# Vector-engine order of work in the final expert pair of the MoE loop: placement-matrix build against collection of the previous pair's output

A Trainium2 kernel in raw Bass, reviewed for correctness before it was run.

## The reference

~~~python
import math
import jax, jax.numpy as jnp
from jax import lax
import numpy as np
D_MODEL = 1024
BATCH = 1
SEQ = 256
DEPTH = 2
DEC_BATCH = 8
DEC_SEQ = 4
PAST_LEN = 2048
PAGE_SIZE = 128
A_WIDTH = D_MODEL
A_GROUPS = 8
A_GROUP_DIM = A_WIDTH // A_GROUPS
A_CHUNK = 128
R_HEADS = 4
R_QK_DIM = D_MODEL // R_HEADS
R_V_DIM = 2 * R_QK_DIM
R_QK_WIDTH = R_HEADS * R_QK_DIM
R_V_WIDTH = R_HEADS * R_V_DIM
R_CHUNK = 128
ROPE_BASE = 10000.0
IN_COLS = 2 * A_WIDTH + 2 * R_QK_WIDTH + 2 * R_V_WIDTH + 2 * D_MODEL
N_GROUPS = 4
EXPERTS_PER_GROUP = 8
N_EXPERTS = N_GROUPS * EXPERTS_PER_GROUP
TOP_K = 2
EXPERT_DIM = 256
EPS = 1e-6
kernel_name = "hybrid_gmlp_retention_hmoe_decode_step"
def rmsnorm(x, g):
    xf = x.astype(jnp.float32)
    y = xf * lax.rsqrt(jnp.mean(xf * xf, axis=-1, keepdims=True) + EPS)
    return (y * g.astype(jnp.float32)).astype(x.dtype)
def layernorm(x, g, b):
    xf = x.astype(jnp.float32)
    mu = jnp.mean(xf, axis=-1, keepdims=True)
    var = jnp.mean(jnp.square(xf - mu), axis=-1, keepdims=True)
    y = (xf - mu) * lax.rsqrt(var + EPS) * g.astype(jnp.float32) + b.astype(jnp.float32)
    return y.astype(x.dtype)
def head_groupnorm(y):
    mu = jnp.mean(y, axis=-1, keepdims=True)
    var = jnp.mean(jnp.square(y - mu), axis=-1, keepdims=True)
    return (y - mu) * lax.rsqrt(var + EPS)
def rotary(x, pos):
    half = x.shape[-1] // 2
    inv_freq = jnp.power(ROPE_BASE, -jnp.arange(half, dtype=jnp.float32) / half)
    ang = pos.astype(jnp.float32)[:, None] * inv_freq[None, :]
    cos = jnp.cos(ang)[None, :, None, :]
    sin = jnp.sin(ang)[None, :, None, :]
    xf = x.astype(jnp.float32)
    x1, x2 = xf[..., :half], xf[..., half:]
    return jnp.concatenate([x1 * cos - x2 * sin, x1 * sin + x2 * cos], axis=-1)
def chunk_spatial_gating(u, v, w_s, b_s):
    B, T, _ = v.shape
    t_pad = -(-T // A_CHUNK) * A_CHUNK
    vp = jnp.pad(v, ((0, 0), (0, t_pad - T), (0, 0)))
    n = t_pad // A_CHUNK
    vg = vp.reshape(B, n, A_CHUNK, A_GROUPS, A_GROUP_DIM)
    causal = jnp.tril(jnp.ones((A_CHUNK, A_CHUNK), dtype=bool))
    ws = jnp.where(causal[None], w_s, jnp.zeros_like(w_s))
    mixed = jnp.einsum("gts,bnsgc->bntgc", ws, vg) + b_s.T[None, None, :, :, None]
    mixed = mixed.reshape(B, t_pad, A_WIDTH)[:, :T]
    return u * mixed
def retention(q, k, v, r0, chunk):
    B, T, H, dk = q.shape
    dv = v.shape[-1]
    n = T // chunk
    log_g = jnp.log1p(-jnp.power(2.0, -5.0 - jnp.arange(H, dtype=jnp.float32)))
    idx = jnp.arange(chunk, dtype=jnp.float32)
    diff = idx[:, None] - idx[None, :]
    decay_mask = jnp.where(diff >= 0, jnp.exp(log_g[:, None, None] * jnp.maximum(diff, 0.0)), 0.0)
    xi = jnp.exp(log_g[:, None] * (idx + 1.0))
    zeta = jnp.exp(log_g[:, None] * (chunk - 1.0 - idx))
    chunk_decay = jnp.exp(log_g * chunk)
    def to_chunks(a):
        return a.astype(jnp.float32).reshape(B, n, chunk, H, a.shape[-1]).transpose(1, 0, 3, 2, 4)
    qc, kc, vc = to_chunks(q), to_chunks(k), to_chunks(v)
    def step(r, inp):
        qi, ki, vi = inp
        scores = jnp.einsum("bhtd,bhsd->bhts", qi, ki) * decay_mask[None]
        inner = jnp.einsum("bhts,bhse->bhte", scores, vi)
        cross = jnp.einsum("bhtd,bhde->bhte", qi, r) * xi[None, :, :, None]
        r_new = r * chunk_decay[None, :, None, None] + jnp.einsum("bhsd,bhse->bhde", ki * zeta[None, :, :, None], vi)
        return r_new, inner + cross
    r_final, out = lax.scan(step, r0.astype(jnp.float32), (qc, kc, vc))
    out = out.transpose(1, 0, 3, 2, 4).reshape(B, T, H, dv)
    return out, r_final
def token_mixing(h, pos, r0, p, l):
    B, T, _ = h.shape
    z = h @ p["w_in"][l]
    sizes = [A_WIDTH, A_WIDTH, R_QK_WIDTH, R_QK_WIDTH, R_V_WIDTH, R_V_WIDTH, D_MODEL, D_MODEL]
    u, v, q, k, vr, gr, ga, gb = jnp.split(z, np.cumsum(sizes)[:-1].tolist(), axis=-1)
    u = jax.nn.gelu(u)
    v = layernorm(jax.nn.gelu(v), p["ln_v_g"][l], p["ln_v_b"][l])
    a = chunk_spatial_gating(u, v, p["w_s"][l], p["b_s"][l])
    q = rotary(q.reshape(B, T, R_HEADS, R_QK_DIM), pos)
    k = rotary(k.reshape(B, T, R_HEADS, R_QK_DIM), pos) * (R_QK_DIM ** -0.5)
    vr = vr.reshape(B, T, R_HEADS, R_V_DIM)
    chunk = R_CHUNK if T % R_CHUNK == 0 else T
    y, r_new = retention(q, k, vr, r0, chunk)
    y = head_groupnorm(y).reshape(B, T, R_V_WIDTH).astype(h.dtype)
    b = jax.nn.silu(gr) * y
    merged = jax.nn.sigmoid(ga) * (a @ p["w_a_out"][l]) + jax.nn.sigmoid(gb) * (b @ p["w_b_out"][l])
    return merged @ p["w_o"][l], r_new.astype(r0.dtype), v
def hier_moe(h, p, l):
    B, T, D = h.shape
    N = B * T
    x = h.reshape(N, D)
    g_logits = (x @ p["w_router_group"][l] + p["b_router_group"][l]).astype(jnp.float32)
    g_prob = jax.nn.softmax(g_logits, axis=-1)
    g_w, g_idx = lax.top_k(g_prob, 1)
    e_logits = (x @ p["w_router_expert"][l] + p["b_router_expert"][l]).astype(jnp.float32)
    e_logits = e_logits.reshape(N, N_GROUPS, EXPERTS_PER_GROUP)
    sel = jnp.broadcast_to(g_idx[:, :, None], (N, 1, EXPERTS_PER_GROUP))
    e_in = jnp.take_along_axis(e_logits, sel, axis=1)[:, 0]
    e_val, e_idx = lax.top_k(e_in, TOP_K)
    e_w = jax.nn.softmax(e_val, axis=-1) * g_w
    expert_id = g_idx * EXPERTS_PER_GROUP + e_idx
    combine = jnp.sum(jax.nn.one_hot(expert_id, N_EXPERTS, dtype=jnp.float32) * e_w[..., None], axis=1)
    gate = jnp.einsum("nd,edf->nef", x, p["w_gate"][l])
    up = jnp.einsum("nd,edf->nef", x, p["w_up"][l])
    hid = jax.nn.silu(gate) * up * combine[..., None].astype(x.dtype)
    out = jnp.einsum("nef,efd->nd", hid, p["w_down"][l])
    return out.reshape(B, T, D)
def run_trunk(x, c, pos, r_init, p):
    r_out, v_out = [], []
    silu_c = jax.nn.silu(c)
    for l in range(DEPTH):
        mod = silu_c @ p["w_mod"][l] + p["b_mod"][l]
        sh1, sc1, gt1, sh2, sc2, gt2 = jnp.split(mod[:, None, :], 6, axis=-1)
        h = rmsnorm(x, p["norm1_g"][l]) * (1.0 + sc1) + sh1
        if r_init is None:
            r0 = jnp.zeros((x.shape[0], R_HEADS, R_QK_DIM, R_V_DIM), jnp.float32)
        else:
            r0 = r_init[l]
        mix, r_new, v_rows = token_mixing(h, pos, r0, p, l)
        x = x + gt1 * mix
        h = rmsnorm(x, p["norm2_g"][l]) * (1.0 + sc2) + sh2
        x = x + gt2 * hier_moe(h, p, l)
        r_out.append(r_new)
        v_out.append(v_rows)
    return rmsnorm(x, p["final_g"]), jnp.stack(r_out), jnp.stack(v_out)
def setup_inputs(seed: int = 0) -> dict:
    key = jax.random.key(seed)
    ks = jax.random.split(key, 24)
    nrm = jax.random.normal
    D = D_MODEL
    f32 = jnp.float32
    return {
        "x_prompt": nrm(ks[0], (BATCH, SEQ, D), f32),
        "x_sample": nrm(ks[1], (DEC_BATCH, DEC_SEQ, D), f32),
        "state_ret": 0.05 * nrm(ks[2], (DEPTH, DEC_BATCH, R_HEADS, R_QK_DIM, R_V_DIM), f32),
        "c_prompt": nrm(ks[3], (BATCH, D), f32),
        "c_sample": nrm(ks[4], (DEC_BATCH, D), f32),
        "w_mod": 0.5 * D ** -0.5 * nrm(ks[5], (DEPTH, D, 6 * D), f32),
        "b_mod": 0.02 * nrm(ks[6], (DEPTH, 6 * D), f32),
        "norm1_g": 1.0 + 0.02 * nrm(ks[7], (DEPTH, D), f32),
        "w_in": D ** -0.5 * nrm(ks[8], (DEPTH, D, IN_COLS), f32),
        "ln_v_g": 1.0 + 0.02 * nrm(ks[9], (DEPTH, A_WIDTH), f32),
        "ln_v_b": 0.02 * nrm(ks[10], (DEPTH, A_WIDTH), f32),
        "w_s": A_CHUNK ** -0.5 * nrm(ks[11], (DEPTH, A_GROUPS, A_CHUNK, A_CHUNK), f32),
        "b_s": 1.0 + 0.02 * nrm(ks[12], (DEPTH, A_GROUPS, A_CHUNK), f32),
        "w_a_out": A_WIDTH ** -0.5 * nrm(ks[13], (DEPTH, A_WIDTH, D), f32),
        "w_b_out": R_V_WIDTH ** -0.5 * nrm(ks[14], (DEPTH, R_V_WIDTH, D), f32),
        "w_o": D ** -0.5 * nrm(ks[15], (DEPTH, D, D), f32),
        "norm2_g": 1.0 + 0.02 * nrm(ks[16], (DEPTH, D), f32),
        "w_router_group": D ** -0.5 * nrm(ks[17], (DEPTH, D, N_GROUPS), f32),
        "b_router_group": 0.01 * nrm(ks[18], (DEPTH, N_GROUPS), f32),
        "w_router_expert": D ** -0.5 * nrm(ks[19], (DEPTH, D, N_EXPERTS), f32),
        "b_router_expert": 0.01 * nrm(ks[20], (DEPTH, N_EXPERTS), f32),
        "w_gate": D ** -0.5 * nrm(ks[21], (DEPTH, N_EXPERTS, D, EXPERT_DIM), f32),
        "w_up": D ** -0.5 * nrm(ks[22], (DEPTH, N_EXPERTS, D, EXPERT_DIM), f32),
        "w_down": EXPERT_DIM ** -0.5 * nrm(ks[23], (DEPTH, N_EXPERTS, EXPERT_DIM, D), f32),
        "final_g": 1.0 + 0.02 * nrm(jax.random.fold_in(key, 99), (D,), f32),
    }
def reference(x_prompt, x_sample, state_ret, c_prompt, c_sample, w_mod, b_mod, norm1_g, w_in,
              ln_v_g, ln_v_b, w_s, b_s, w_a_out, w_b_out, w_o, norm2_g, w_router_group,
              b_router_group, w_router_expert, b_router_expert, w_gate, w_up, w_down, final_g):
    p = dict(w_mod=w_mod, b_mod=b_mod, norm1_g=norm1_g, w_in=w_in, ln_v_g=ln_v_g, ln_v_b=ln_v_b,
             w_s=w_s, b_s=b_s, w_a_out=w_a_out, w_b_out=w_b_out, w_o=w_o, norm2_g=norm2_g,
             w_router_group=w_router_group, b_router_group=b_router_group,
             w_router_expert=w_router_expert, b_router_expert=b_router_expert,
             w_gate=w_gate, w_up=w_up, w_down=w_down, final_g=final_g)
    pos_prompt = jnp.arange(x_prompt.shape[1], dtype=jnp.int32)
    pos_sample = PAST_LEN + jnp.arange(x_sample.shape[1], dtype=jnp.int32)
    y_prompt, state_ret_prompt, _ = run_trunk(x_prompt, c_prompt, pos_prompt, None, p)
    y_sample, state_ret_sample, state_chunk_v_sample = run_trunk(x_sample, c_sample, pos_sample, state_ret, p)
    return (y_prompt, y_sample, state_ret_prompt, state_ret_sample, state_chunk_v_sample)
_drawn_inputs = setup_inputs
def setup_inputs(seed=0):
    import zlib
    import numpy as np
    out = dict(_drawn_inputs(seed))
    spreads = {}
    factors = {'ln_v_g': 2.761,
     'ln_v_b': 2.86,
     'b_s': 7.474,
     'norm2_g': 3.329,
     'b_router_group': 8.0,
     'b_router_expert': 6.963,
     'final_g': 2.856}
    for name, (base, spread) in spreads.items():
        noise = np.random.default_rng([zlib.crc32(name.encode()), seed]).standard_normal(out[name].shape)
        drawn = base * np.exp(spread * noise) if base else spread * noise
        out[name] = __import__('jax').numpy.asarray(drawn.astype(out[name].dtype))
    for name, factor in factors.items():
        out[name] = (out[name] * factor).astype(out[name].dtype)
    return out
~~~

## The kernel before

This version passed the check below.

Parts that the change does not touch are left out, as marked.

~~~python
import math
from contextlib import ExitStack
import numpy as np
import concourse.bass as bass
from concourse import mybir
D = 1024
SEQ = 256
DEPTH = 2
NB, NT = 8, 4
NS = NB * NT
TOK = SEQ + NS
PAST = 2048
P = 128
KT = D // P
HEADS, DK, DV = 4, 256, 512
QKW, VW = HEADS * DK, HEADS * DV
GROUPS, PER_GROUP, FE = 4, 8, 256
NE = GROUPS * PER_GROUP
ROWS = 1 + NB
EPS = 1e-6
SLOT = 4096
RING = 4
CAP = 64
OCAP = 128
PACK = 2 * TOK
HGW = PACK + OCAP
SORTED = -(-PACK // P)
PAIRS = NE // 2
NOVER = (2 * TOK) // (CAP + 1)
MODS = 12
SLOT_STEPS = (
# ... lines 32 to 35 left out
SLOT_OF = {s: n for n, s in enumerate(SLOT_STEPS)}
TOKEN_SLOTS = len(SLOT_STEPS)
MOE_SLOTS = NE // 2 * 3
LAYER_SLOTS = TOKEN_SLOTS + MOE_SLOTS
AHEAD = 6
LATE_FINAL = [(1, 2, 3), (1, 2, 3)]
# ... lines 42 to 76 left out
STEPS = [layer_steps(l) for l in range(DEPTH)]
LAST_MODS = [[("mod", (1, i)) for i in range(4, AHEAD)], []]
GROUPS_OF_MODS = {
# ... lines 80 to 87 left out
FOLD_OF = {m: (l, name, n) for (l, name), group in GROUPS_OF_MODS.items() for n, m in enumerate(group)}
YBANK = 7
RIDE = P + NS
SEVEN_KINDS = ("u", "ga", "a", "q", "k", "vr", "gr")
SEVEN_TILES = ["m1", "m3", "c11", "m5", "m6", "m7", "m4"]
# ... lines 93 to 95 left out
SEVEN_AT = {s: n for n, s in enumerate((l, s) for l in range(DEPTH) for s in STEPS[l] if seven(s))}
BENT_AT = {s: n for n, s in enumerate((l, s) for l in range(DEPTH) for s in STEPS[l] if seven(s) and s[0] in ("v", "u", "ga", "gr"))}
# ... lines 98 to 173 left out
LOADS, LAST_TILE = [], {}
# ... lines 175 to 194 left out
LOAD_AT = {key: n for n, key in enumerate(LOADS)}
assert len(LOADS) == DEPTH * LAYER_SLOTS
HALVED = [key[1][0] == "pair" or key == (0, ("v", 0)) for key in LOADS]
REST_TURN = [sum(HALVED[n % RING:n + 1:RING]) for n in range(len(LOADS))]
MOD_TURN = {m: n for n, m in enumerate(key[1][1] for key in LOADS if key[1][0] == "mod")}
# ... lines 200 to 213 left out
CONSTS = {}
# ... lines 215 to 225 left out
CW = _at
CFIRST = P + ROWS + 1
PFIRST = 6 * KT + 2 * KT
PARAMS = {}
# ... lines 230 to 236 left out
PW = _at
def decay(head):
    return math.log1p(-(2.0 ** (-5 - head)))
def constants():
# ... lines 241 to 254 left out
    pos = np.concatenate([np.arange(SEQ), np.tile(PAST + np.arange(NT), NB)]).astype(f)
# ... lines 256 to 288 left out
QK_AT = 0
MERGED_AT = QK_AT + 2 * KT * TOK
VV_AT = MERGED_AT + KT * TOK
SG_AT = VV_AT + 2 * VW + DV
WORK = SG_AT + 2 * VW + DV
TURNS = 6
SUM_BANKS = (6, 7, 2, 3, 4, 5)
VARS = 3 + 2 * HEADS + 1
LN_DONE = 3
B_DONE = 2 * HEADS + 1
NORMS = 2 * DEPTH
SAMPLES = slice(SEQ, TOK)
TTILES = ((0, P), (1, P), (2, NS))
def build(nc, stream, consts, params, x_in, c_in, gfin, y_out, state_out, state_sample_out, v_out):
    f32, i32 = mybir.dt.float32, mybir.dt.int32
    ALU, ACT, AX = mybir.AluOpType, mybir.ActivationFunctionType, mybir.AxisListType
    with ExitStack() as ctx:
        def sb(name, shape, dt=f32):
            return ctx.enter_context(nc.sbuf_tensor(name, shape, dt))
        def sem(name):
            return ctx.enter_context(nc.semaphore(name))
# ... lines 310 to 339 left out
        sorted_rows = [nc.dram_tensor(f"sorted_rows{l}", (PACK, D), f32).ap() for l in range(DEPTH)]
        ps = [ctx.enter_context(nc.psum_tensor(f"ps{b}", [P, 512], f32)) for b in range(8)]
# ... lines 342 to 474 left out
        sorted_loaded = [sem(f"sorted_loaded{t}") for t in range(SORTED)]
        pt_ready = sem("pt_ready")
        silu_ready = sem("silu_ready")
        over_gu_loaded = sem("over_gu_loaded")
# ... lines 479 to 514 left out
        RIGHT, LEFT = slice(P, TOK), slice(0, P)
# ... lines 516 to 684 left out
        def _(pe):
# ... lines 686 to 815 left out
            for l in range(DEPTH):
# ... lines 817 to 1026 left out
                for p in range(PAIRS):
# ... lines 1028 to 1076 left out
                    if p >= 1:
                        wait_reads(pe, tiles(l, ("pair", p - 1), ("y0", "y1")))
                        pe.wait_ge(pt_ready, l * PAIRS + p)
                        scatter(l, p - 1, range(0, 6))
                    out = wait_free(pe, (l, pair, "t"), [(l, pair, "gu")])
# ... lines 1082 to 1098 left out
                wait_reads(pe, tiles(l, ("pair", PAIRS - 1), ("y0", "y1")))
                pe.wait_ge(pt_ready, l * PAIRS + PAIRS)
                for ft in range(KT):
                    scatter(l, PAIRS - 1, [ft])
# ... lines 1103 to 1353 left out
        def _(dve):
# ... lines 1355 to 1473 left out
            def gated_add(out, gate, f, key, n):
# ... lines 1475 to 1478 left out
                dve.tensor_tensor(xT[:, f, SAMPLES], xT[:, f, SAMPLES], part_s, ALU.add).then_inc(x_ready, 1)
            def build_pt(buf):
                dve.scalar_tensor_tensor(part, rows4[:, 0, :], slotcol[:, :], rows4[:, 2, :], ALU.is_equal, ALU.mult)
                dve.scalar_tensor_tensor(pt[:, buf, :], rows4[:, 1, :], slotcol[:, :], rows4[:, 3, :], ALU.is_equal, ALU.mult)
# ... lines 1483 to 1632 left out
            for l in range(DEPTH):
# ... lines 1634 to 1671 left out
                    elif step == ("u", 0):
                        join(l, step, *parts_of(step)[1:])
                    elif step == ("u", 1):
                        turn_weights(l, step)
                        layer_norm(vn[:, 1, :], 1, l, R("lng"), R("lnb"))
                        join(l, step, *parts_of(step)[1:])
                    elif kind == "ga":
                        turn_weights(l, step)
                        if i == 1:
                            token_sums(uT, sums_u)
                        join(l, step, *parts_of(step)[1:])
                    elif kind == "vr":
                        if i == 0:
                            dve.wait_ge(v_stored, l * 16 + 16)
                        turn_weights(l, step)
                        join(l, step, *parts_of(step)[1:])
                    elif kind == "gr":
                        turn_weights(l, step)
                        join(l, step, *parts_of(step)[1:])
                    elif step == ("v", 1):
                        turn_weights(l, step)
                        join(l, step, *parts_of(step)[1:])
                        turn_first(l, ("u", 0))
                        dve.wait_ge(rest_loaded, 32)
                        dve.wait_ge(params_loaded[l], 16)
                        for tt in range(2):
                            settle()
                            wait_reads(dve, [(l, ("v", 0), f"p{tt}")])
                            dve.wait_ge(bent, BENT_AT[l, step] + 1)
                            moments_of([vn[:, tt, 0:512], vn[:, tt, 512:1024]], tt, l)
                        settle()
                        wait_reads(dve, [(l, ("v", s), "s") for s in range(2)])
                        dve.bn_stats(stats[:, 0, :], work[:, VV_AT + 2 * D:VV_AT + 2 * D + 2 * P])
                        settle()
                        dve.bn_aggr(moments[:, 2, :], stats[:, 0:1, :]).then_inc(fold_ready, 1)
                        turn_rest(l, ("u", 0))
                        layer_norm(vn[:, 0, :], 0, l, R("lng"), R("lnb"))
                    elif step == ("lnfold", 0):
                        out = wait_made(dve, (l, step, "t"))
                        taken(dve.tensor_copy(moments[:, 0, :], out[:, 0:2]), (l, step, "t"))
                        settle()
                        dve.tensor_tensor(moments[:, 3, 0:1], moments[:, 2, 0:1], moments[:, 0, 0:1], ALU.subtract)
                        settle()
                        dve.tensor_tensor(moments[:, 3, 1:2], moments[:, 3, 0:1], moments[:, 3, 0:1], ALU.mult).then_inc(fold_ready, 1)
                    elif step == ("lnfold", 1):
                        out = wait_made(dve, (l, step, "t"))
                        taken(dve.tensor_copy(moments[:, 3, :], out[:, 0:2]), (l, step, "t"))
                        settle()
                        dve.tensor_tensor(moments[:, 0, 1:2], moments[:, 0, 1:2], moments[:, 3, 1:2], ALU.add).then_inc(var_ready, 1)
                    elif kind == "mix":
                        if i == 0:
                            dve.wait_ge(bent, BENT_AT[l, ("u", 1)] + 1)
                        if i == 2:
                            layer_norm(work[:, VV_AT + 2 * D:VV_AT + 2 * D + 2 * P], 2, l, R("lngs"), R("lnbs"))
                        c, g = i // 2, 4 * (i % 2)
                        out = wait_made(dve, (l, step, "t"))
                        dve.tensor_tensor(mixed, out[:, :], R("bs")[:, g * P:g * P + 512], ALU.add)
                        settle()
                        us = uT[:, g:g + 4, c * P:c * P + P]
                        taken(dve.tensor_tensor(us, us, cut(mixed, 4, P), ALU.mult), (l, step, "t"))
                        settle()
                    elif kind == "mixs":
                        out = wait_made(dve, (l, step, "t"))
                        pair = cut(mixed[:, 0:2 * NS], 2, NS)
                        bias = R("bss").rearrange("p (s j t) -> p s j t", s=2, j=4)[:, :, i, :]
                        dve.tensor_tensor(pair, cut(out[:, 0:2 * NS], 2, NS), bias, ALU.add)
                        settle()
                        us = uT.rearrange("p (s j) t -> p s j t", s=2)[:, :, i, SAMPLES]
                        taken(dve.tensor_tensor(us, us, pair, ALU.mult), (l, step, "t"))
                        settle()
                    elif kind == "a":
                        turn_weights(l, step)
                        gates, sums = parts_of(step), quarters(step)
                        if i == 0:
                            dve.wait_ge(bent, BENT_AT[l, ("ga", 1)] + 1)
                        wait_made(dve, (l, step, "c11"))
                        taken(dve.tensor_tensor(gates[0], gates[0], out_of(l, step, "c11"), ALU.mult), (l, step, "c11"))
                        join(l, step, *sums)
                        settle()
                        for n in range(3):
                            dve.tensor_tensor(gates[1 + n], gates[1 + n], sums[n], ALU.mult)
                    elif kind in ("q", "k"):
                        dst = qT if kind == "q" else kT
                        turn_weights(l, step)
                        wait_made(dve, (l, step, "c11"))
                        taken(rotate(dst, 2 * i, RIGHT, out_of(l, step, "c11")), (l, step, "c11"))
                        c12, c22, c21 = quarters(step)
                        join(l, step, c12, c22, c21)
                        settle()
                        rotate(dst, 2 * i + 1, RIGHT, c12)
                        rotate(dst, 2 * i + 1, LEFT, c22)
                        rotate(dst, 2 * i, LEFT, c21)
                        dve.nop().then_inc(turned_ready, 1)
                    elif kind == "scs":
                        dve.wait_ge(qm_zero, l + 1)
                        xis = C("xis").rearrange("p (m b t) -> p m b t", m=KT, b=NB)
                        for b in range(NB):
                            last = dve.tensor_tensor(qm[:, b, :, NT * b:NT * b + NT], qT[:, :, SEQ + NT * b:SEQ + NT * b + NT], xis[:, :, b, :], ALU.mult)
                        last.then_inc(qm_ready, 1)
                        out = wait_made(dve, (l, step, "t"))
                        each = out[:, 0:NS].rearrange("p (o t) -> p o t", o=1).broadcast_to([P, HEADS, NS])
                        taken(dve.tensor_tensor(cut(scs[:, :], HEADS, NS), each, cut(C("masks"), HEADS, NS), ALU.mult), (l, step, "t"))
                    elif kind == "sc":
                        out = wait_made(dve, (l, step, "t"))
                        mask = C("decay")[:, 2 * i * P:2 * i * P + 2 * P]
                        dve.tensor_tensor(scT[:, 0:2, :], cut(out[:, 0:2 * P], 2, P), cut(mask, 2, P), ALU.mult)
                        taken(dve.tensor_tensor(scT[:, 2, :], out[:, 2 * P:3 * P], mask[:, 0:P], ALU.mult), (l, step, "t"))
                    elif kind in ("r1", "y"):
                        c = 0 if kind == "r1" else 1
                        key = (l, step, f"y{c}")
                        settle()
                        out = wait_made(dve, key)
                        moments_of([out[:, :]], n_var, l)
                        settle()
                        rows = sg[:, c, i * DV:i * DV + DV]
                        if step == ("r1", 0):
                            dve.wait_ge(bent, BENT_AT[l, ("gr", 3)] + 1)
                        taken(dve.scalar_tensor_tensor(rows, out[:, :], moments[:, n_var % 2, 0:1], rows, ALU.subtract, ALU.mult), key)
                        n_var += 1
                    elif kind == "st":
                        state = cut(ring[LOAD_AT[l, step] % RING][:, :], HEADS, 2, DV)
                        for dt in range(2):
                            for h in range(HEADS):
                                key = (l, step, f"{dt}{h}")
                                out = wait_made(dve, key)
                                taken(dve.scalar_tensor_tensor(state[:, h, dt, :], state[:, h, dt, :], math.exp(decay(h) * NT), out[:, :], ALU.mult, ALU.add), key)
                    elif kind == "ysum":
                        settle()
                        out = wait_made(dve, (l, "ysample"))
                        moments_of([out[:, :]], n_var, l)
                        settle()
                        wait_reads(dve, [(l, ("gr", n), "s") for n in range(4)])
                        taken(dve.scalar_tensor_tensor(sgs, out[:, :], moments[:, n_var % 2, 0:1], sgs, ALU.subtract, ALU.mult), (l, "ysample"))
                        n_var += 1
                    elif kind == "bt" and i % 2 == 1:
                        out = wait_made(dve, (l, step, "t"))
                        tt, q = i // 4, i % 4
                        taken(dve.tensor_copy(bT[:, 4 * q:4 * q + 4, tt * P:tt * P + P], cut(out[:, :], 4, P)), (l, step, "t"))
                    elif kind == "gc":
                        wait_reads(dve, [(l, ("bts", 0), "t")] + [(l, ("bt", n), "t") for n in range(8)])
                        token_sums(bT, sums_b)
                    elif kind == "b":
                        turn_weights(l, step)
                        f = 2 * i
                        sums = quarters(step)
                        if i == 0:
                            wait_reads(dve, tiles(l, ("gb", 0), ("c0", "c1", "c2", "c3")) + tiles(l, ("gb", 1), ("c0", "c1")) + tiles(l, ("gc", 1), ("c2", "c3")))
                        wait_made(dve, (l, step, "c11"))
                        taken(dve.tensor_tensor(rope[:, 0:1, RIGHT], sgb[:, f:f + 1, RIGHT], out_of(l, step, "c11"), ALU.mult), (l, step, "c11"))
                        join(l, step, *sums)
                        settle()
                        dve.tensor_tensor(rope[:, 1:2, RIGHT], sgb[:, f + 1:f + 2, RIGHT], sums[0], ALU.mult)
                        dve.tensor_tensor(rope[:, 1:2, LEFT], sgb[:, f + 1:f + 2, LEFT], sums[1], ALU.mult)
                        dve.tensor_tensor(rope[:, 0:1, LEFT], sgb[:, f:f + 1, LEFT], sums[2], ALU.mult)
                        settle()
                        last = dve.tensor_tensor(merged[:, f:f + 2, :], merged[:, f:f + 2, :], rope[:, :, :], ALU.add)
                        if i >= 2:
                            last.then_inc(merged_ready, 1)
                    elif kind == "o":
                        for c in range(4):
                            key = (l, step, f"c{c}")
                            gated_add(wait_made(dve, key), mod_of(l)[:, 2 * KT:3 * KT, :], 4 * i + c, key, norm_of(l, 2))
                    elif kind == "logits":
                        choose(l)
                    elif kind == "place":
                        places(l)
                    elif kind == "offsets":
                        offsets(l)
                assert n_var == VARS
                gate = mod_of(l)[:, 5 * KT:6 * KT, :]
                for p in range(PAIRS):
                    pair = ("pair", p)
                    out = wait_made(dve, (l, pair, "gu"))
                    dve.wait_ge(silu_ready, l * PAIRS + p + 1)
                    up = cut(out[:, :], 4, 2, 64)[:, :, 1, :]
                    taken(dve.tensor_tensor(hid[:, :, :], hid[:, :, :], up, ALU.mult), (l, pair, "gu"))
                    if p == 0:
                        wait_reads(dve, tiles(l, pair, ("bc0", "bc1", "bc2")))
                        first = dve.value_load(novi[0:1, 0:1], min_val=0, max_val=DEPTH * NOVER)
                        number = dve.value_load(novi[0:1, 1:2], min_val=0, max_val=NOVER)
                        with dve.If(number > 0):
                            dve.tensor_scalar(slotcol[:, :], slotcol[:, :], float(NE * CAP), None, ALU.add)
                            settle()
                            with dve.Fori(0, number) as n:
                                o = first + n
                                dve.wait_ge(over_hidden, o * TURNS + 2)
                                up = cut(ps[2][:, :], 4, 2, 64)[:, :, 1, :]
                                dve.tensor_tensor(over_hid, over_hid, up, ALU.mult).then_inc(over_hidden, 1)
                                build_pt(0)
                                settle()
                                dve.wait_ge(over_down_made, o + 2)
                                dve.tensor_copy(yslot[:, 512:1024], ps[5][:, :]).then_inc(over_hidden, 1)
                                for ft in range(KT):
                                    dve.wait_ge(over_sum_made, o * KT + (ft + 1))
                                    out = ps[SUM_BANKS[ft % len(SUM_BANKS)]]
                                    dve.tensor_tensor(hT[:, ft, :], hT[:, ft, :], out[:, 0:TOK], ALU.add).then_inc(over_sum_taken, 1)
                            settle()
                            dve.tensor_copy(slotcol[:, :], C("slotcol"))
                            settle()
                    if p == PAIRS - 1:
                        build_pt(p % 2).then_inc(pt_ready, 1)
                        for ft in range(KT):
                            key = (l, ("pair", p - 1), f"c{ft}")
                            out = wait_made(dve, key)
                            dve.scalar_tensor_tensor(xT[:, ft, 0:SEQ], out[:, 0:SEQ], gate[:, ft, 0:1], xT[:, ft, 0:SEQ], ALU.mult, ALU.add)
                            taken(dve.tensor_tensor(hT[:, ft, SAMPLES], hT[:, ft, SAMPLES], out[:, SAMPLES], ALU.add), key)
                    else:
                        if p >= 1:
                            collect(l, p - 1)
                        build_pt(p % 2).then_inc(pt_ready, 1)
                    out = wait_made(dve, (l, pair, "y1"))
                    taken(dve.tensor_copy(yslot[:, 512:1024], out[:, :]), (l, pair, "y1"))
                    if p == PAIRS - 3 and l + 1 < DEPTH:
                        dve.wait_ge(head_next, 16)
                        scale(l + 1, 1)
                    if p == PAIRS - 2:
                        settle()
                        for k in range(KT):
                            dve.scalar_tensor_tensor(xT[:, k, 0:SEQ], hT[:, k, 0:SEQ], gate[:, k, 0:1], xT[:, k, 0:SEQ], ALU.mult, ALU.add)
                settle()
                hs, x_s = by_sequence(hT[:, :, :]), by_sequence(xT[:, :, :])
                dve.tensor_tensor(hs, hs, of_rows(gate), ALU.mult)
                settle()
                dve.tensor_tensor(x_s, x_s, hs, ALU.add)
                settle()
                for ft in range(KT):
                    key = (l, ("pair", PAIRS - 1), f"c{ft}")
                    gated_add(wait_made(dve, key), gate, ft, key, norm_of(l + 1, 1))
            invert((DEPTH, "ss1"))
            for k in range(KT):
                dve.scalar_tensor_tensor(hT[:, k, :], xT[:, k, :], gfs[:, k:k + 1], rms, ALU.mult, ALU.mult).then_inc(y_ready, 1)
def kernel(**inputs):
    import concourse.bacc as bacc
    from concourse.bass_utils import run_bass_kernel_spmd
    a = {k: np.asarray(v) for k, v in inputs.items()}
    f = a["x_prompt"].dtype
    def feature_major(x):
        return np.ascontiguousarray(x.reshape(-1, KT, P).transpose(2, 1, 0))
    stream = np.zeros((DEPTH, LAYER_SLOTS, P, SLOT), f)
    def k_tiles(w):
        return w.reshape(-1, P, w.shape[1]).transpose(1, 0, 2).reshape(P, -1)
    sizes = [("u", D), ("v", D), ("q", QKW), ("k", QKW), ("vr", VW), ("gr", VW), ("ga", D), ("gb", D)]
    starts, at = {}, 0
    for name, width in sizes:
        starts[name] = at
        at += width
    for l in range(DEPTH):
        for (kind, i), n in SLOT_OF.items():
            if kind == "mod":
                block = k_tiles(a["w_mod"][l][:, i * 512:i * 512 + 512])
            elif kind in ("vr", "gr"):
                w = a["w_in"][l][:, starts[kind]:starts[kind] + VW].reshape(D, HEADS, DV)
                block = k_tiles(w[:, :, i * P:i * P + P].reshape(D, 512))
            elif kind in starts:
                at = starts[kind] + i * 512
                block = k_tiles(a["w_in"][l][:, at:at + 512])
            elif kind == "a":
                block = k_tiles(a["w_a_out"][l][:, i * 512:i * 512 + 512])
            elif kind == "b":
                block = k_tiles(a["w_b_out"][l][:, i * 256:i * 256 + 256])
            elif kind == "o":
                block = k_tiles(a["w_o"][l][:, i * 512:i * 512 + 512])
            else:
                block = a["state_ret"][l, i].reshape(HEADS, 2, P, DV).transpose(2, 0, 1, 3).reshape(P, SLOT)
            stream[l, n] = block
        for e in range(NE):
            gate = a["w_gate"][l, e].reshape(D, 4, 1, 64)
            up = a["w_up"][l, e].reshape(D, 4, 1, 64)
            stream[l, TOKEN_SLOTS + e // 2 * 3 + e % 2] = k_tiles(np.concatenate([gate, up], axis=2).reshape(D, 512))
            half = stream[l, TOKEN_SLOTS + e // 2 * 3 + 2][:, e % 2 * 2 * D:(e % 2 + 1) * 2 * D]
            half[:] = k_tiles(a["w_down"][l, e])
    stream = stream.reshape(DEPTH * LAYER_SLOTS, P, SLOT)
    params = np.zeros((DEPTH + 1, P, PW), f)
    def every(x):
        return np.broadcast_to(x.reshape(1, -1), (P, x.size))
    for ll in range(DEPTH + 1):
        l = min(ll, DEPTH - 1)
        def put(name, value):
            at, width = PARAMS[name]
            params[ll][:, at:at + width] = value.reshape(P, width)
        def by_quarter(x):
            return np.broadcast_to(x.reshape(2, 4, P).transpose(1, 0, 2)[:, None], (4, NS, 2, P))
        put("bmod", a["b_mod"][l].reshape(6 * KT, P).T)
        put("g1", a["norm1_g"][l].reshape(KT, P).T)
        put("g2", a["norm2_g"][l].reshape(KT, P).T)
        put("lng", every(a["ln_v_g"][l]))
        put("lnb", every(a["ln_v_b"][l]))
        put("lngs", by_quarter(a["ln_v_g"][l]))
        put("lnbs", by_quarter(a["ln_v_b"][l]))
        put("bs", every(a["b_s"][l]))
        put("bss", every(np.tile(a["b_s"][l][:, :NT], (1, NB))))
        put("wst", a["w_s"][l].transpose(2, 0, 1))
        corner = a["w_s"][l][:, :NT, :NT].transpose(2, 0, 1).reshape(NT, 2, 4, NT)
        put("wss", np.broadcast_to(corner.transpose(2, 0, 1, 3)[:, None, :, :, None, :], (4, NB, NT, 2, NB, NT)))
        router = np.concatenate([a["w_router_group"][l], a["w_router_expert"][l]], axis=1)
        put("wr", k_tiles(router))
        params[ll][:GROUPS, PARAMS["br"][0]] = a["b_router_group"][l]
        params[ll][GROUPS:GROUPS + NE, PARAMS["br"][0]] = a["b_router_expert"][l]
    x = np.concatenate([a["x_prompt"].reshape(SEQ, D), a["x_sample"].reshape(NS, D)])
    c = np.zeros((P, KT, 32), f)
    c[:, :, :ROWS] = feature_major(np.concatenate([a["c_prompt"], a["c_sample"]]))
    arrays = {
        "stream": stream, "consts": constants(), "params": params, "x_in": feature_major(x), "c_in": c,
        "gfin": np.ascontiguousarray(a["final_g"].reshape(KT, P).T),
    }
    outs = {
        "y_out": (P, KT, TOK), "state_out": (DEPTH * HEADS, P, 2 * DV),
        "state_sample_out": (DEPTH * NB, P, SLOT), "v_out": (DEPTH, P, 2 * P),
    }
    nc = bacc.Bacc("TRN2", target_bir_lowering=False, num_devices=1)
    args = [nc.dram_tensor(n, v.shape, mybir.dt.from_np(v.dtype), kind="ExternalInput").ap() for n, v in arrays.items()]
    args += [nc.dram_tensor(n, s, mybir.dt.from_np(np.dtype(f)), kind="ExternalOutput").ap() for n, s in outs.items()]
    build(nc, *args)
    r = run_bass_kernel_spmd(nc, [arrays], core_ids=[0]).results[0]
    y = np.asarray(r["y_out"]).transpose(2, 1, 0).reshape(TOK, D)
    state = np.asarray(r["state_out"]).reshape(DEPTH, 1, HEADS, P, 2, DV).transpose(0, 1, 2, 4, 3, 5)
    state_sample = np.asarray(r["state_sample_out"]).reshape(DEPTH, NB, P, HEADS, 2, DV).transpose(0, 1, 3, 4, 2, 5)
    v = np.asarray(r["v_out"]).reshape(DEPTH, 4, NB, NT, 2, P).transpose(0, 2, 3, 4, 1, 5)
    return (
        np.ascontiguousarray(y[:SEQ]).reshape(1, SEQ, D),
        np.ascontiguousarray(y[SEQ:]).reshape(NB, NT, D),
        np.ascontiguousarray(state).reshape(DEPTH, 1, HEADS, DK, DV),
        np.ascontiguousarray(state_sample).reshape(DEPTH, NB, HEADS, DK, DV),
        np.ascontiguousarray(v).reshape(DEPTH, NB, NT, D),
    )
~~~

## The change

In the last expert pair, the vector engine now first adds the previous pair's scattered sums from PSUM into `xT` and `hT`, and only then builds its own placement matrix with `build_pt`. The PSUM tiles `c0` to `c7` are released earlier, so the tensor engine can go on through its banks sooner. The matrix is needed only by the closing scatter after the loop. The order now matches the other pairs with `p >= 1`, which already call `collect` before `build_pt`.

~~~diff
--- before.py
+++ after.py
@@ -1868,14 +1868,14 @@
                             settle()
                             dve.tensor_copy(slotcol[:, :], C("slotcol"))
                             settle()
                     if p == PAIRS - 1:
-                        build_pt(p % 2).then_inc(pt_ready, 1)
                         for ft in range(KT):
                             key = (l, ("pair", p - 1), f"c{ft}")
                             out = wait_made(dve, key)
                             dve.scalar_tensor_tensor(xT[:, ft, 0:SEQ], out[:, 0:SEQ], gate[:, ft, 0:1], xT[:, ft, 0:SEQ], ALU.mult, ALU.add)
                             taken(dve.tensor_tensor(hT[:, ft, SAMPLES], hT[:, ft, SAMPLES], out[:, SAMPLES], ALU.add), key)
+                        build_pt(p % 2).then_inc(pt_ready, 1)
                     else:
                         if p >= 1:
                             collect(l, p - 1)
                         build_pt(p % 2).then_inc(pt_ready, 1)
~~~

## The check

The check is the build for the chip, then a run in the instruction-level simulator with its race detector on. The run must end, and the outputs must be finite and agree with the reference within bounds. The ways it can end:

A. it passes
B. a data race: two accesses to the same memory (SBUF, PSUM or DRAM) that nothing orders, a PSUM bank conflict among them
C. a semaphore race: a wait that different increments can meet, or an increment or clear that is not ordered with a wait and can change what the wait sees
D. deadlock or hang: instructions wait on each other for ever, whether the build finds the cycle, the simulator stops, or the run times out
E. NaN or inf turns up in an output or on the way
F. wrong values: finite, but they differ from the reference by more than the check allows
G. a read of memory that was never written or still holds another tile's data, or an access out of bounds
H. the build refuses the kernel: no space, an operand or instruction that the hardware rules do not allow, or a check of the builder such as low-precision accumulation
I. the chip stops the program with an error

## The review, before the run

`PAIRS` is 16, so the edit touches only p = 15 of each layer. `build_pt(15 % 2).then_inc(pt_ready, 1)` moves from before the eight-tile loop to after it.

**Semaphore counts.** `pt_ready` still rises once per pair, 16 per layer. In trip p the tensor engine waits for `l * PAIRS + p`. At p = 15 that is 15 builds, the last made in the vector engine's trip 14. Only the closing `pe.wait_ge(pt_ready, l * PAIRS + PAIRS)` needs the moved build. It comes after the last pair's `y0` and `y1` reads.

**Deadlock.** The vector engine now waits for `c0` to `c7` of pair 14 before it builds matrix 15. Those scatters need matrix 14 and the `y1` copy of pair 14, both earlier in its stream, and pair 14's `y0` read. Both versions wait for all eight tiles before the pair-15 `y1` copy, so no visible cycle appears. The other pairs with `p >= 1` already run in this order.

**`pt` buffer 1.** It was last read by the scatter of pair 13. `collect(l, 13)` in trip 14 waited for those results. Building later can only be safer.

**`hT[:, ft, SAMPLES]`.** It was last written by `collect(l, 13)` in trip 14. The explicit `settle()` under `if p == PAIRS - 2` follows that, so this accumulation stays ordered. The `settle()` after the pair loop covers the later `hs` read.

**`part`, `rows4`, `slotcol`.** The loop touches none of them under those names. No shapes, layouts or arithmetic change.

**`xT[:, ft, 0:SEQ]`: least trusted.** At the end of trip 14 the vector engine runs `settle()` and then eight instructions `dve.scalar_tensor_tensor(xT[:, k, 0:SEQ], hT[:, k, 0:SEQ], ...)`. None of them carries an increment and no `settle()` follows. Trip 15 waits for `gu` and `silu_ready` and multiplies `hid`. The moved-up loop then reads and rewrites the same `xT[:, ft, 0:SEQ]`.

In the old order `build_pt` stood between. It writes `part` and `pt[:, buf, :]` and must then combine the two. Its tail is left out, but this kernel puts `settle()` before every visible dependent read on this engine, as between writing and reading `mixed`. So `build_pt` almost certainly contains one. That inner drain also retired the eight `xT` writes, and the new order puts it after the loop.

Other synchronisation does not obviously close the gap:
- The scatter of `c0` to `c5` waits for pair 14's `y0`/`y1` reads and for `pt_ready`. The `y1` copy and the increment both precede the `xT` writes in the vector stream.
- The first later increment visible on the vector engine is `taken` on pair 15's `gu`. The tensor engine waits for that in `wait_free(pe, (l, pair, "t"), [(l, pair, "gu")])`, after `scatter(l, p - 1, range(0, 6))`. So `c0` carries no proof that the `xT` writes landed.
- `wait_made` does not seem to drain, since the `r1` and `ysum` branches call `settle()` just before it.

For ft = 0, seven more `xT` instructions and the `hid` product lie between write and read, with no drain or semaphore. The Trainium skill's VectorE page says that the engine's pipeline flush does not make a same-engine read-after-write safe. It also reports that one intervening op removed the stale read on silicon. The numbers could therefore come out right, but a detector that wants a drain or a semaphore chain would still report the pair.

The main doubt is whether the detector counts distance in the instruction stream as order. The kernel's regular use of `settle()` suggests that it does not.

Chances: A 21%, B 70%, C 1%, D 3%, E 0.5%, F 3%, G 0.5%, H 0.5%, I 0.5%.

Forecast: B

## The result

The version failed with a data race.

~~~text
RaceCondition: Single-core race (core 0)
READ(xT) without proper synchronization with prior op WRITE(xT) which is DVE instruction #857, but this READ is only synchronized with DVE instructions through #856.
Prior Instruction I-12606 : DVE TensorScalarPtr out=[dt.float32@xT_set:[[2304, 128], [1, 256]]] in=[dt.float32@hT_set:[[2304, 128], [1, 256]], dt.float32@mods_set+360:[[864, 128], [1, 1]], dt.float32@xT_set:[[2304, 128], [1, 256]]] op0=AluOpType.mult reverse0=False op1=AluOpType.add reverse1=False apply_transpose=False is_tensor_scalar_addr=False is_scalar_tensor_tensor=True is_tensor_tensor_scan=False negate_second_output=False 
Current Instruction I-12618 : DVE TensorScalarPtr wait:S[acc_ready6]>=87 out=[dt.float32@xT_set:[[2304, 128], [1, 256]]] in=[dt.float32@ps6_set:[[512, 128], [1, 256]], dt.float32@mods_set+360:[[864, 128], [1, 1]], dt.float32@xT_set:[[2304, 128], [1, 256]]] op0=AluOpType.mult reverse0=False op1=AluOpType.add reverse1=False apply_transpose=False is_tensor_scalar_addr=False is_scalar_tensor_tensor=True is_tensor_tensor_scan=False negate_second_output=False 
~~~

## The repair

A later version passed the same check. Against the failing version:

~~~diff
--- before.py
+++ after.py
@@ -1863,42 +1863,42 @@
                                 dve.tensor_copy(yslot[:, 512:1024], ps[5][:, :]).then_inc(over_hidden, 1)
                                 for ft in range(KT):
                                     dve.wait_ge(over_sum_made, o * KT + (ft + 1))
                                     out = ps[SUM_BANKS[ft % len(SUM_BANKS)]]
                                     dve.tensor_tensor(hT[:, ft, :], hT[:, ft, :], out[:, 0:TOK], ALU.add).then_inc(over_sum_taken, 1)
                             settle()
                             dve.tensor_copy(slotcol[:, :], C("slotcol"))
                             settle()
                     if p == PAIRS - 1:
+                        settle()
                         for ft in range(KT):
                             key = (l, ("pair", p - 1), f"c{ft}")
                             out = wait_made(dve, key)
                             dve.scalar_tensor_tensor(xT[:, ft, 0:SEQ], out[:, 0:SEQ], gate[:, ft, 0:1], xT[:, ft, 0:SEQ], ALU.mult, ALU.add)
                             taken(dve.tensor_tensor(hT[:, ft, SAMPLES], hT[:, ft, SAMPLES], out[:, SAMPLES], ALU.add), key)
+                        settle()
+                        hs, x_s = by_sequence(hT[:, :, :]), by_sequence(xT[:, :, :])
+                        dve.tensor_tensor(hs, hs, of_rows(gate), ALU.mult)
                         build_pt(p % 2).then_inc(pt_ready, 1)
+                        dve.tensor_tensor(x_s, x_s, hs, ALU.add)
                     else:
                         if p >= 1:
                             collect(l, p - 1)
                         build_pt(p % 2).then_inc(pt_ready, 1)
                     out = wait_made(dve, (l, pair, "y1"))
                     taken(dve.tensor_copy(yslot[:, 512:1024], out[:, :]), (l, pair, "y1"))
                     if p == PAIRS - 3 and l + 1 < DEPTH:
                         dve.wait_ge(head_next, 16)
                         scale(l + 1, 1)
                     if p == PAIRS - 2:
                         settle()
                         for k in range(KT):
                             dve.scalar_tensor_tensor(xT[:, k, 0:SEQ], hT[:, k, 0:SEQ], gate[:, k, 0:1], xT[:, k, 0:SEQ], ALU.mult, ALU.add)
-                settle()
-                hs, x_s = by_sequence(hT[:, :, :]), by_sequence(xT[:, :, :])
-                dve.tensor_tensor(hs, hs, of_rows(gate), ALU.mult)
-                settle()
-                dve.tensor_tensor(x_s, x_s, hs, ALU.add)
                 settle()
                 for ft in range(KT):
                     key = (l, ("pair", PAIRS - 1), f"c{ft}")
                     gated_add(wait_made(dve, key), gate, ft, key, norm_of(l + 1, 1))
             invert((DEPTH, "ss1"))
             for k in range(KT):
                 dve.scalar_tensor_tensor(hT[:, k, :], xT[:, k, :], gfs[:, k:k + 1], rms, ALU.mult, ALU.mult).then_inc(y_ready, 1)
 def kernel(**inputs):
     import concourse.bacc as bacc
~~~

## Which parts matter

Each of these was run through the same check:

- only the part of the repair at lines 1872 to 1872 (from `for ft in range(KT):`) of the failing version: passed the check
- only the part of the repair at lines 1877 to 1878 (from `build_pt(p % 2).then_inc(pt_ready, 1)`) of the failing version: failed with a data race, as before
- only the part of the repair at lines 1891 to 1895 (from `settle()`) of the failing version: failed with a data race, as before

## Why

**The fault.** The edit moves `build_pt(p % 2).then_inc(pt_ready, 1)` behind the eight-tile loop of the last pair. That call had stood between two dependent groups of vector-engine instructions. After the move, nothing that the detector accepts makes the first read of the second group wait until the write it depends on has landed.

**Writer.** Trip p = 14 (`PAIRS` is 32 // 2 = 16) ends under `if p == PAIRS - 2:`. There `settle()` is followed by eight instructions `dve.scalar_tensor_tensor(xT[:, k, 0:SEQ], hT[:, k, 0:SEQ], gate[:, k, 0:1], xT[:, k, 0:SEQ], ALU.mult, ALU.add)`. None carries an increment.

**Reader.** Trip p = 15 multiplies `hid` and then enters the loop. Each trip of it reads and rewrites `xT[:, ft, 0:SEQ]`.

**The message.** The prior instruction writes `xT_set` at offset 0, 256 elements wide, from `hT_set` and `mods_set+360`. A token row is 288 wide and `KT` is 8, which gives the 2304 stride, so offset 0 means k = 0. `5 * KT` gate rows of `ROWS` = 9 give 360. The current instruction reads the same `xT` bytes together with `ps6_set`, so it is the loop's first `scalar_tensor_tensor`, ft = 0.

It waits on `acc_ready6`, which tells it that the PSUM tile is ready. The detector credits it with vector instructions through #856, and the write is #857. Knowledge therefore stops one instruction short of the `xT` writes.

The tensor-engine chain does not help. In trip 15, `scatter(l, p - 1, range(0, 6))` waits for pair 14's `y0` and `y1` reads and for `pt_ready` at `l * PAIRS + 15`. The `y1` copy and that increment both precede the `xT` writes in the vector stream.

**Why the old order passed.** In the old order `build_pt` stood between the `hid` product and the loop. Its `pt_ready` increment cannot be what ordered c0, because that scatter needs only 15 builds. An ordering point inside `build_pt`, such as a `settle()` between writing its two parts and combining them, fits. Its tail is left out, so this is inferred.

**The repair.** The `settle()` placed just before `for ft in range(KT):` removes the fault. Alone it passed the check. It puts the same ordering call that this engine uses elsewhere between the eight `xT` writes and the loop's reads. By its use there it adds the missing order; its body is not shown, so how it does so cannot be read off.

The other parts have nothing to do with this race:
- The lines after the loop move the `hs` and `x_s` work around `build_pt`. Alone they failed as before, because their `settle()` comes after the racing read.
- Removing the old `settle()`, `hs` and `x_s` lines behind the pair loop also failed as before. It belongs with that move.

**Not settled.** The bodies of `settle()` and of `build_pt`'s tail are not shown. The detector stopped at k = 0. By the code, tiles k = 1 and 2 and the second layer have the same pattern, but no printed message reports them. Tiles 6 and 7 are scattered outside `range(0, 6)`, in lines left out, perhaps after the tensor engine's wait for pair 15's `gu` read, which follows the `xT` writes in the vector stream.

## On a chip

The Trainium skill's VectorE page says the pipeline flush does not make a same-engine read-after-write safe, so the pair is unordered in principle; a stale read would drop the folded-in `hT` sums from prompt columns of `xT`. The page also reports that one intervening vector op removed the stale read, and by the code at least the `hid` product and several other instructions lie between each write and its read, so visible harm on a chip is unlikely, but this was not run.

## The review in hindsight

The forecast was right and named the racing pair. The deciding step was to ask what the moved call had been doing for its neighbours: "That inner drain also retired the eight `xT` writes, and the new order puts it after the loop." The review then closed the other possible route by checking that the visible vector-engine events for which the scatter of `c0` waits precede the `xT` writes in the vector stream. The tool's "only synchronized with DVE instructions through #856" agrees with that.

Its counts for `pt_ready`, and its reading that the `pt` buffer and the `hT` sample columns were safe, are not contradicted by any run. With the single `settle()` before the loop, the moved `build_pt` passes, so the move is sound apart from the lost ordering.

The remaining doubt, whether distance in the instruction stream counts as order, was stated openly and is answered by the run: it does not. There is no real flaw to name.

## What to carry to other kernels

When a block is moved on one engine, list the ordering points inside it as well as its operands: its neighbours may rely on a drain they never mention. For each pair of dependent instructions the block used to separate, find the `settle()` or semaphore that still stands between them. The race detector did not accept intervening instructions on the same engine as order, and a wait on another engine's semaphore helps only if that engine's signal is itself ordered after the completion of the write.
